# A change to a kernel

A Trainium2 kernel in raw Bass. Each change is traced through the code before it is run; then its result is given, and at the end why.

## The inputs

From the reference program:

~~~python
D_MODEL = 1024
BATCH = 1
SEQ = 512
DEPTH = 2
CHUNK = 64
HEAD_DIM = 64
NORM_EPS = 1e-6
D_FF = 2816
A_HEADS = 4
A_LEFT_CHUNKS = 8
A_REL_PAST = 128
A_REL_SIZE = CHUNK + A_REL_PAST
B_HEADS = 4
B_CONV = 4
C_Q_HEADS = 8
C_KV_HEADS = 2
C_WINDOW = 128
C_WINDOW_CHUNKS = C_WINDOW // CHUNK
ROPE_THETA = 10000.0
N_BRANCH = 3
N_ADA = 9
A_W = A_HEADS * HEAD_DIM
B_W = B_HEADS * HEAD_DIM
C_QW = C_Q_HEADS * HEAD_DIM
C_KVW = C_KV_HEADS * HEAD_DIM
IN_SIZES = (A_W, A_W, A_W, 3 * B_W, B_W, B_HEADS, B_HEADS, C_QW, C_KVW, C_KVW, N_BRANCH * D_MODEL)
IN_TOTAL = 3 * A_W + 4 * B_W + 2 * B_HEADS + C_QW + 2 * C_KVW + N_BRANCH * D_MODEL
F32 = jnp.float32
kernel_name = 'hybrid_chunk_causal_encoder_block'
_drawn_inputs = setup_inputs
def setup_inputs(seed: int = 0) -> dict:
    key = jax.random.key(seed)
    ks = jax.random.split(key, 24)
    def nrm(k, shape, scale):
        return jax.random.normal(k, shape, jnp.float32) * scale
    def gain(k, shape):
        return 1.0 + 0.05 * jax.random.normal(k, shape, jnp.float32)
    dt = jnp.exp(jax.random.uniform(ks[12], (DEPTH, B_HEADS), jnp.float32, math.log(1e-3), math.log(1e-1)))
    return {
        'x': nrm(ks[0], (BATCH, SEQ, D_MODEL), 1.0),
        'c': nrm(ks[1], (BATCH, D_MODEL), 1.0),
        'ada_w': nrm(ks[2], (DEPTH, D_MODEL, N_ADA * D_MODEL), 0.5 * D_MODEL ** -0.5),
        'ada_b': nrm(ks[3], (DEPTH, N_ADA * D_MODEL), 0.1),
        'ffn1_norm_g': gain(ks[4], (DEPTH, D_MODEL)),
        'ffn1_w_in': nrm(ks[5], (DEPTH, D_MODEL, 2 * D_FF), D_MODEL ** -0.5),
        'ffn1_w_out': nrm(ks[6], (DEPTH, D_FF, D_MODEL), D_FF ** -0.5),
        'mix_norm_g': gain(ks[7], (DEPTH, D_MODEL)),
        'mix_w_in': nrm(ks[8], (DEPTH, D_MODEL, IN_TOTAL), D_MODEL ** -0.5),
        'a_rel_bias': nrm(ks[9], (DEPTH, A_HEADS, A_REL_SIZE), 0.5),
        'b_conv_w': nrm(ks[10], (DEPTH, B_CONV, 3 * B_W), B_CONV ** -0.5),
        'b_a_log': jnp.log(jax.random.uniform(ks[11], (DEPTH, B_HEADS), jnp.float32, 1.0, 16.0)),
        'b_dt_bias': dt + jnp.log(-jnp.expm1(-dt)),
        'b_norm_g': gain(ks[13], (DEPTH, HEAD_DIM)),
        'c_sinks': nrm(ks[14], (DEPTH, C_Q_HEADS), 1.0),
        'w_up_a': nrm(ks[15], (DEPTH, A_W, D_MODEL), A_W ** -0.5),
        'w_up_b': nrm(ks[16], (DEPTH, B_W, D_MODEL), B_W ** -0.5),
        'w_up_c': nrm(ks[17], (DEPTH, C_QW, D_MODEL), C_QW ** -0.5),
        'mix_w_out': nrm(ks[18], (DEPTH, D_MODEL, D_MODEL), D_MODEL ** -0.5),
        'ffn2_norm_g': gain(ks[19], (DEPTH, D_MODEL)),
        'ffn2_w_in': nrm(ks[20], (DEPTH, D_MODEL, 2 * D_FF), D_MODEL ** -0.5),
        'ffn2_w_out': nrm(ks[21], (DEPTH, D_FF, D_MODEL), D_FF ** -0.5),
        'final_norm_g': gain(ks[22], (D_MODEL,)),
    }
def setup_inputs(seed=0):
    import zlib
    import numpy as np
    out = dict(_drawn_inputs(seed))
    spreads = {}
    factors = {'ffn1_norm_g': 5.019,
     'mix_norm_g': 3.318,
     'a_rel_bias': 3.478,
     'b_norm_g': 6.765,
     'c_sinks': 46.651,
     'ffn2_norm_g': 5.062}
    for name, (base, spread) in spreads.items():
        noise = np.random.default_rng([zlib.crc32(name.encode()), seed]).standard_normal(out[name].shape)
        drawn = base * np.exp(spread * noise) if base else spread * noise
        out[name] = jnp.asarray(drawn.astype(out[name].dtype))
    for name, factor in factors.items():
        out[name] = (out[name] * factor).astype(out[name].dtype)
    return out
~~~

## The kernel

This version passes the check below. Parts that the changes do not touch are left out, as marked.

~~~python
from contextlib import ExitStack
import numpy as np
import concourse.bass as bass
from concourse import mybir
F32 = mybir.dt.float32
F32R = mybir.dt.float32r
ALU = mybir.AluOpType
ACT = mybir.ActivationFunctionType
AX = mybir.AxisListType
P = 128
D_MODEL, SEQ, DEPTH = 1024, 512, 2
CHUNK, HEAD = 64, 64
D_FF = 2816
EPS = 1e-6
KD = D_MODEL // P
TT = SEQ // P
NCH = SEQ // CHUNK
F_HALF = (12, 10)
KMAX = max(F_HALF)
ADA_FIRST, ADA_LAYER, ADA_MAIN = 16, 72, 56
# ... lines 21 to 27 stand in the diff
M_C, M_A, M_IN = 8, 31, 44
U_UP, U_OUT = MIX + M_IN, MIX + M_IN + 8
NEG = -1e30
assert 2 * (sum(F_HALF) * P) == 2 * D_FF and U_OUT + 8 == 2 * SUB
# ... lines 32 to 39 left out
ACROSS_SLOTS, OWN_SLOTS = range(0, 6), range(6, 8)
# ... lines 41 to 43 left out
HALF = CHUNK // 2
# ... lines 45 to 50 left out
    def __init__(self, sem, per_layer, credit=0):
        self.sem, self.per_layer, self.credit = sem, per_layer, credit
    def at(self, layer, n):
        return layer * self.per_layer + (n + self.credit)
def encoder_kernel(nc, a, out):
    ctx = ExitStack()
    with ctx:
        base = [16512]
        def place(name, shape, dt, at=None):
# ... lines 60 to 68 left out
        uh = place("uh", [P, KD, SEQ], F32R)
        ul = place("ul", [P, KD, SEQ], F32R)
        RAW0 = base[0]
        raw = place("raw", [P, RAW, KMAX * P], F32)
        WH0 = base[0]
        wh = place("wh", [P, 2, KMAX * P], F32R)
        wl = place("wl", [P, 2, KMAX * P], F32R)
        ada_raw = place("ada_raw", [P, 2, KD * P], F32)
        ada_sum = place("ada_sum", [P, 6 * 24], F32)
        mod = place("mod", [P, 16], F32)
        gate_sum = place("gate_sum", [P, KD], F32)
        cond = place("cond", [P, KD * P], F32)
        ada_b = place("ada_b", [P, 6 * 24], F32)
        norm_g = place("norm_g", [P, 6, KD], F32)
        final_g = place("final_g", [P, KD], F32)
        scale_eff = place("scale_eff", [P, KD], F32)
        scale_0 = place("scale_0", [P, KD], F32)
# ... lines 86 to 89 left out
        eps = place("eps", [P, 3], F32)
        shift_out = place("shift_out", [P, 2], F32)
# ... lines 92 to 114 left out
        ab_T = place("ab_T", [P, SEQ], F32)
        gb = place("gb", [P, 2 * 8 * CHUNK], F32)
        warm = place("warm", [P, 2], F32)
# ... lines 118 to 124 stand in the diff
        silu_s = place("silu_s", [P, 2, SEQ], F32, A0 + 61440)
        hh = place("hh", [P, KMAX, SEQ], F32R, A0)
        hl = place("hl", [P, KMAX, SEQ], F32R, A0 + KMAX * 2048)
# ... lines 128 to 151 left out
        xn = [place(f"xn{d}", [P, SEQ], F32, tails[d]) for d in range(KD)]
# ... lines 153 to 162 left out
        PS = ctx.enter_context(nc.psum_tensor("PS", [P, 8, SEQ], F32))
# ... lines 164 to 167 left out
        def sig(name, per_layer=0, credit=0):
            return Signal(ctx.enter_context(nc.semaphore(name)), per_layer, credit)
        arrived = [sig(f"arrived{j}", 16 * UNITS // RAW) for j in range(RAW)]
        hi_ready = sig("hi_ready", UNITS, RAW)
        lo_ready = sig("lo_ready", UNITS, RAW)
        unit_done = sig("unit_done", UNITS, 2)
        yh_done = sig("yh_done")
        yl_done = sig("yl_done")
        ssq_all = sig("ssq_all")
        row_used = sig("row_used")
        shift_mm = sig("shift_mm")
        shift_done = sig("shift_done")
        scaled_out = sig("scaled_out")
# ... lines 181 to 183 left out
        cond_in = sig("cond_in")
        cond_done = sig("cond_done")
        layer_in = sig("layer_in", 16 * 5)
# ... lines 187 to 192 stand in the diff
        ada0_in = [sig(f"ada0_in{j}") for j in range(ADA_LOTS)]
        ada_in = [sig(f"ada_in{j}") for j in range(2)]
        ada_step = sig("ada_step", ADA_LAYER, ADA_FIRST)
# ... lines 196 to 200 left out
        norm_mm = sig("norm_mm", 3)
        rstd_mm = sig("rstd_mm", 3)
        root_done = sig("root_done", 3)
        rstd_done = sig("rstd_done", 3)
        t_done = sig("t_done", 24)
        uh_done = sig("uh_done", 24)
        ul_done = sig("ul_done", 24)
        silu_done = sig("silu_done", 44, 2)
# ... lines 209 to 212 left out
        sq_done = sig("sq_done", 24)
        ssq_done = sig("ssq_done", 18)
# ... lines 215 to 301 left out
        def half_columns(m, lv, which, slots=range(8)):
            return m[:, slots[0]:slots[-1] + 1, :].rearrange("p s (b two w) -> p (s b) two w", two=2, w=2 ** lv)[:, :, which, :]
        def half_bank(bank, lv, slots=range(8), at=0):
            return PS[:, bank, at + slots[0] * HALF:at + (slots[-1] + 1) * HALF].rearrange("p (b w) -> p b w", w=2 ** lv)
        def u_made(q, lv, late=False):
            return U_STEPS * q + (2 * lv + late if 0 < lv < LEVELS - 1 else U_STEPS if lv else 1)
        def u_ready(q, lv):
# ... lines 309 to 314 stand in the diff
            return (0, 16, 24)[sub] + (8 * half if sub != 1 else 0) + d
        @block.sync
        def _(e):
# ... lines 318 to 324 left out
            e.dma_start(norm_g[:, :, :], a["norm_g"]).then_inc(consts_in.sem, 16)
            def ada_lot(lot):
                e.dma_start(ada0[:, lot, :, :, :], a["ada_first"][lot]).then_inc(ada0_in[lot].sem, 16)
            def load(l, m, j, src, K, norms=0):
                if norms and j < 2:
                    e.wait_ge(shift_mm.sem, norms)
                n = l * UNITS + (4 * m + j + 1)
                e.wait_ge(hi_ready.sem, n)
                e.wait_ge(lo_ready.sem, n)
                e.dma_start(raw[:, j, 0:K * P], src).then_inc(arrived[j].sem, 16)
            for l in range(DEPTH):
                def ffn(first, name):
                    m0 = first // RAW
                    for half, F in enumerate(F_HALF):
# ... lines 339 to 357 stand in the diff
                        m0 += F // 2
                        with e.Fori(0, 2) as i:
                            for j in range(4):
                                load(l, m0 + i, j, a[f"{name}_out{half}"][l * 8 + 4 * i + j], F)
# ... lines 362 to 368 left out
                e.dma_start(small[:, :], a["small"][l]).then_inc(layer_in.sem, 16)
                for j in range(4):
# ... lines 371 to 377 stand in the diff
                with e.Fori(0, 2) as i:
                    for j in range(4):
                        load(l, U_OUT // RAW + i, j, a["mix_out"][l * 8 + 4 * i + j], KD)
                ffn(2 * SUB, "ffn2")
# ... lines 382 to 387 left out
        def _(e):
# ... lines 389 to 396 left out
                e.dma_start(ada_raw[:, j, :], a["ada_w"][u]).then_inc(ada_in[j].sem, 16)
# ... lines 398 to 406 left out
            def spread_rows(l):
# ... lines 408 to 415 left out
                for c in range(2):
                    half = slice(64 * c, 64 * c + 64)
# ... lines 418 to 437 left out
        def _(e):
            def unit(l, n, j, K, bank, xh, xl, waits=None, ks=None, used=False):
                ks = range(K) if ks is None else ks
                if ks[0] == 0:
                    e.wait_ge(lo_ready.sem, n + (1 + RAW))
                for k in ks:
                    if waits is not None:
                        waits(k)
                    for w, v in ((wh, xh), (wh, xl), (wl, xh)):
                        mm = e.matmul(PS[:, bank, :], w[:, j % 2, k * P:(k + 1) * P], v[:, k, :],
                                      start=(k == 0 and w is wh and v is xh), stop=(k == K - 1 and w is wl))
                    if used and k < K - 1:
                        mm.then_inc(row_used.sem, 1)
                if ks[-1] == K - 1:
                    mm.then_inc(unit_done.sem, 1)
            def first_sums(k):
                e.wait_ge(ada0_in[k].sem, 16)
                if k >= 2:
                    e.wait_ge(ada_step.sem, 2 * (k - 1))
                for kt in range(KD):
                    for h in range(4):
# ... lines 459 to 484 stand in the diff
                                  start=True, stop=True)
                mm.then_inc(rstd_mm.sem, 1)
            def token_sums(v, first, last):
                for t in range(TT):
                    for g in range(4):
                        mm = e.matmul(PS[32 * g:32 * g + 32, 6, t:t + 1], v[:, t * P + 32 * g:t * P + 32 * g + 32],
# ... lines 491 to 502 stand in the diff
                mm.then_inc(norm_mm.sem, 1)
                unit(l, n, 0, KD, banks[0], yh, yl, row_there, range(3, 5))
                e.wait_ge(rstd_done.sem, rstd_done.at(l, s + 1))
                spread()
# ... lines 507 to 519 stand in the diff
                    e.wait_ge(uh_done.sem, uh_done.at(l, 8 * s + k + 1))
                    e.wait_ge(ul_done.sem, ul_done.at(l, 8 * s + k + 1))
                unit(l, n + 2, 2, KD, bank, uh, ul, row_there)
            def settle():
                e.sem_inc(settled.sem, 1)
            def norm(l, s):
                e.wait_ge(ssq_done.sem, ssq_done.at(l, 6 * (s + 1)))
                token_sums(ssq[:, :], True, False)
# ... lines 528 to 540 stand in the diff
                for half, F in enumerate(F_HALF):
                    def in_unit(i, j):
                        n = l * UNITS + 4 * i + (n0 + j)
                        f = l * 44 + 2 * i + (base_f + F_HALF[0] * half + j // 2)
                        e.wait_ge((h_done if j % 2 else silu_done).sem, f + 1)
                        unit(l, n, j, KD, (0, 2, 1, 3)[j], uh, ul)
# ... lines 547 to 558 stand in the diff
                            in_unit(i, j)
                    n0 += 2 * F
                    fs = base_f + (F_HALF[0] if half == 0 else 22)
                    with e.Fori(0, 2) as i:
                        for j in range(4):
                            n = l * UNITS + 4 * i + (n0 + j)
                            e.wait_ge(x_done.sem, l * 40 + 4 * i + (out_index(l, s, half, j) + 1))
# ... lines 566 to 570 left out
            def mixing(l):
# ... lines 572 to 578 left out
                def gates(quarters):
                    for _ in range(quarters):
                        g, part = divmod(at_quarter[0], 4)
# ... lines 582 to 600 left out
                for m in range(3, 9):
# ... lines 602 to 610 left out
                    if m == 7:
                        e.wait_ge(tables_in.sem, 16 * 10)
                        e.wait_ge(ab_copied.sem, ab_copied.at(l, 1))
                        for t in range(TT):
                            for g in range(4):
                                c0 = t * P + 32 * g
# ... lines 617 to 938 left out
                def out_unit(d):
# ... lines 940 to 949 left out
                    e.wait_ge(lo_ready.sem, n + (1 + RAW))
                    for k in range(KD):
                        mm = e.matmul(PS[:, 7, :], wl[:, 1, k * P:(k + 1) * P], uh[:, k, :], start=False, stop=k == KD - 1)
                    mm.then_inc(unit_done.sem, 1)
                for d in range(KD):
                    out_unit(d)
            e.wait_ge(mean_in.sem, 16)
# ... lines 957 to 963 stand in the diff
                ffn(l, 2, 2 * SUB)
            norm(DEPTH, 0)
        def steps(e, l, first, count, K, nxt, split, use, to_norm=False, deferred=None):
            bodies, m0 = count // 4, first // 4
            def body(i, last):
                for j in range(4):
                    if last and to_norm and j == 3:
                        pass
                    elif j < 2:
                        split(l, m0, i, j + 2, K)
                    elif not last:
                        split(l, m0 + 1, i, j - 2, K)
                    elif nxt is not None:
                        split(l, m0 + 1, i, j - 2, nxt)
                    use(i, j)
            peeled = 1 if deferred is not None or bodies == 2 else 0
            if deferred is not None:
                deferred()
                split(l, m0 + 1, 0, 0, K)
                use(0, 0)
                use(0, 1)
                split(l, m0 + 1, 0, 1, K)
                use(0, 2)
                use(0, 3)
            elif peeled:
                body(0, False)
            if bodies > 2:
                with e.Fori(peeled, bodies - 1) as i:
                    body(i, False)
            body(bodies - 1, True)
        @block.scalar
        def _(e):
            def split(l, m0, i, j, K):
                e.wait_ge(arrived[j].sem, l * (16 * UNITS // RAW) + 16 * i + 16 * (m0 + 1))
                e.wait_ge(unit_done.sem, l * UNITS + 4 * i + (4 * m0 + j + 1))
                e.activation(wh[:, j % 2, 0:K * P], raw[:, j, 0:K * P], ACT.Copy).then_inc(hi_ready.sem, 1)
            def multiplied(l, n, i=0):
                e.wait_ge(unit_done.sem, l * UNITS + 4 * i + (n + 3))
            def square(l, s, d):
                if d >= 3:
                    e.wait_ge(ssq_done.sem, ssq_done.at(l, 6 * (s + 1) + d - 2))
                e.activation(ssq[:, :] if d == 0 else sq[:, d % 2, :], x[:, d, :], ACT.Square).then_inc(sq_done.sem, 1)
            def scaled(l, s, d):
                if d == 0:
                    e.wait_ge(mods_done.sem, mods_done.at(l, s + 1))
                e.activation(scaled_rows(s)[0][:, d, :], x[:, d, :], ACT.Identity, scale=scale_eff[:, d:d + 1],
                             bias=eps[:, 2:3]).then_inc(yh_done.sem, 1)
            def root(l, s):
# ... lines 1012 to 1018 stand in the diff
                e.activation(h32[:, 1, :], PS[:, 6, :], ACT.Copy).then_inc(rstd_kept.sem, 1)
                split(l, n // 4, 0, 2, KD)
                for k in range(KD):
                    if k < KD - 1:
                        e.wait_ge(row_used.sem, (KD - 1) * q + k + 1)
                    else:
                        multiplied(l, n + 1)
                    e.wait_ge(t_done.sem, t_done.at(l, 8 * s + k + 1))
                    e.activation(uh[:, k, :], t_buf[:, k % 4, :], ACT.Identity, bias=mod[:, k:k + 1])\
                        .then_inc(uh_done.sem, 1)
                split(l, n // 4, 0, 3, KD)
            def ffn(l, s, first, last):
                base_f = 22 * (s // 2)
                for half, F in enumerate(F_HALF):
                    f0 = base_f + F_HALF[0] * half
                    def use_in(i, j):
# ... lines 1035 to 1044 stand in the diff
                        else:
# ... lines 1046 to 1052 stand in the diff
                        if half == 1:
                            d = 4 * i + j
                            if d == 1:
                                e.activation(warm[:, 0:1], eps[:, 0:1], ACT.Sqrt)
                            e.wait_ge(x_done.sem, x_done.at(l, out_index(l, s, half, d) + 1))
# ... lines 1058 to 1065 left out
            def mixing(l):
                e.wait_ge(layer_in.sem, layer_in.at(l, 80))
                def ahead(n):
                    split(l, (n + 2) // 4, 0, (n + 2) % 4, KD)
# ... lines 1070 to 1076 stand in the diff
                    multiplied(l, MIX + m)
                    e.activation(dst, PS[:, bank, :], ACT.Silu if m in (6, 7) else ACT.Copy).then_inc(in_done.sem, 1)
                def projected_a(i):
                    multiplied(l, MIX + M_A + i)
                    e.activation(pc[:, i, :], PS[:, 7, :], ACT.Copy).then_inc(in_done.sem, 1)
# ... lines 1082 to 1195 left out
                for t in range(TT):
# ... lines 1197 to 1200 left out
                    for h in range(8):
                        score = PS[:, 2 * (t % 2) + h // 4, (h % 4) * P:(h % 4 + 1) * P] if t else sco[:, h, cols]
                        e.activation(sco[:, h, cols], score, ACT.Exp, scale=HEAD ** -0.5 if t else 1.0,
                                     bias=mx[:, 16 + h:17 + h], accum_out=mx[:, 32 + h:33 + h])
# ... lines 1205 to 1238 left out
                for t in range(TT):
                    w = (t + 1) * P
                    e.wait_ge(negmax_done.sem, negmax_done.at(l, 4 + t + 1))
                    for h in range(4):
                        sh = sco[:, 2 * h:2 * h + 2, :].rearrange("p a n -> p (a n)")
                        last = e.activation(sh[:, 0:w], sh[:, 0:w], ACT.Exp, bias=mx[:, 16 + h:17 + h],
# ... lines 1245 to 1257 left out
                def sigmoids(d):
                    e.wait_ge(gate_back[d % 2].sem, gate_back[d % 2].at(l, 48 * (d // 2 + 1)))
                    for b in range(3):
                        last = e.activation(g_in[d % 2][b][:, :], g_in[d % 2][b][:, :], ACT.Sigmoid)
# ... lines 1262 to 1282 left out
            e.sem_inc(hi_ready.sem, RAW)
            e.wait_ge(cond_k_in.sem, 16)
            e.activation(cond_k[:, :], cond_k[:, :], ACT.Silu).then_inc(cond_done.sem, 1)
            for d in range(KD):
                e.wait_ge(x_in[d // 2].sem, 16)
                square(0, -1, d)
# ... lines 1289 to 1313 stand in the diff
                ffn(l, 0, 0, False)
                norm(l, 1, SUB)
                mixing(l)
# ... lines 1317 to 1320 left out
        def _(e):
            TTo, TS, STT = e.tensor_tensor, e.tensor_scalar, e.scalar_tensor_tensor
            def split(l, m0, i, j, K):
                e.wait_ge(hi_ready.sem, l * UNITS + 4 * i + (4 * m0 + j + 1 + RAW))
                TTo(wl[:, j % 2, 0:K * P], raw[:, j, 0:K * P], wh[:, j % 2, 0:K * P], ALU.subtract)\
                    .then_inc(lo_ready.sem, 1)
            def multiplied(l, n, i=0):
                e.wait_ge(unit_done.sem, l * UNITS + 4 * i + (n + 3))
            def add_square(l, s, d, every=False):
                if d == 0 or (d == KD - 1 and not every):
                    return
                e.wait_ge(sq_done.sem, sq_done.at(l, 8 * (s + 1) + d + 1))
                if d >= 2:
                    e.wait_ge(ssq_done.sem, ssq_done.at(l, 6 * (s + 1) + d - 1))
# ... lines 1335 to 1341 stand in the diff
            def inverse_root(l, s):
                e.wait_ge(root_done.sem, root_done.at(l, s + 1))
                e.reciprocal(rstd_tok[:, :], root_tok[:, :]).then_inc(rstd_done.sem, 1)
            def shift_and_scale(l, s):
                e.wait_ge(ada_step.sem, ada_step.at(l, (0, 32, 56)[s]))
                q, v = bass.ds(l * 3 + s, 1), bass.ds(l * 72 + 24 * s, 16)
                TTo(mod[:, :], ada_sum[:, v], ada_b[:, v], ALU.add).then_inc(mod_done.sem, 1)
# ... lines 1349 to 1353 left out
            def norm(l, s, n):
                q = norm_index(l, s)
                scaled_lo(l, s, KD - 1)
                inverse_root(l, s)
                split(l, n // 4, 0, 1, KD)
                e.wait_ge(rstd_kept.sem, q + 1)
                def scaled(k):
                    if k >= 4:
                        e.wait_ge(ul_done.sem, ul_done.at(l, 8 * s + k - 3))
                    STT(out=t_buf[:, k % 4, :], in0=x[:, k, :], scalar=scale_eff[:, k:k + 1], in1=h32[:, 1, :],
                        op0=ALU.mult, op1=ALU.mult).then_inc(t_done.sem, 1)
                for k in range(4):
                    scaled(k)
                split(l, n // 4, 0, 2, KD)
                for k in range(KD):
                    e.wait_ge(uh_done.sem, uh_done.at(l, 8 * s + k + 1))
                    STT(out=ul[:, k, :], in0=t_buf[:, k % 4, :], scalar=mod[:, k:k + 1], in1=uh[:, k, :],
                        op0=ALU.add, op1=ALU.subtract).then_inc(ul_done.sem, 1)
# ... lines 1372 to 1378 stand in the diff
                        accum_out=shift_out[:, j:j + 1]).then_inc(shift_done.sem, 1)
            def times_root(l, n, banks, dsts):
                for j in range(2):
                    multiplied(l, n + j)
                    TTo(dsts[j], h32[:, 1, :], PS[:, banks[j], :], ALU.mult).then_inc(scaled_out.sem, 1)
            def ada_unit(l, pair, j, u):
                e.wait_ge(ada_in[j].sem, l * (16 * ADA_LAYER // 2) + 16 * pair + 16)
                STT(out=ada_raw[:, j, :], in0=ada_raw[:, j, :], scalar=1.0, in1=cond[:, :], op0=ALU.mult, op1=ALU.mult,
                    accum_out=ada_sum[:, bass.ds(u, 1)]).then_inc(ada_step.sem, 1)
# ... lines 1388 to 1399 left out
            def residual(l, s, half, d, bank):
                STT(out=x[:, d, :], in0=PS[:, bank, :], scalar=gate_eff[:, d:d + 1], in1=x[:, d, :],
                    op0=ALU.mult, op1=ALU.add).then_inc(x_done.sem, 1)
            def ffn(l, s, first, last):
                base_f = 22 * (s // 2)
                for half, F in enumerate(F_HALF):
                    f0 = base_f + F_HALF[0] * half
                    def use_in(i, j):
                        if j % 2 == 0:
                            return
                        f = l * 44 + 2 * i + (f0 + j // 2)
# ... lines 1411 to 1419 stand in the diff
                                .then_inc(h_done.sem, 1)
                        e.wait_ge(hh_done.sem, f + 1)
                        slot = bass.ds(2 * i + j // 2, 1)
                        TTo(hl[:, slot, :].rearrange("p a n -> p (a n)"), h32[:, j // 2, :],
                            hh[:, slot, :].rearrange("p a n -> p (a n)"), ALU.subtract).then_inc(hl_done.sem, 1)
                        if s == 0:
                            for b in range(2):
# ... lines 1427 to 1436 stand in the diff
                    next_norm = (l, 1) if s == 0 else (l + 1, 0)
                    to_norm = half == 1 and next_norm[0] < DEPTH
# ... lines 1439 to 1453 left out
            def mixing(l):
# ... lines 1455 to 1792 left out
                for d in range(KD):
# ... lines 1794 to 1797 left out
                    for b in (2, 1):
                        e.wait_ge(up_part.sem, up_part.at(l, 2 * d + 3 - b))
                        last = TTo(up_m[:, b, :], g_in[d % 2][b][:, :], PS[:, 3 * (d % 2) + b, :], ALU.mult)
# ... lines 1801 to 1830 left out
            e.wait_ge(consts_in.sem, 16 * 6)
            STT(out=scale_0[:, :], in0=ada_b[:, KD:2 * KD], scalar=1.0, in1=norm_g[:, 0, :], op0=ALU.add, op1=ALU.mult)\
                .then_inc(mod_done.sem, 1)
# ... lines 1834 to 1870 stand in the diff
                    norm(l, 0, 0)
                ffn(l, 0, 0, False)
                norm(l, 1, SUB)
# ... lines 1874 to 1881 left out
def _units(w, cols):
    L, K, _ = w.shape
# ... lines 1884 to 1888 left out
def _layout(i):
    f32 = np.float32
    L = DEPTH
    i = {k: np.asarray(v) for k, v in i.items()}
# ... lines 1893 to 1900 stand in the diff
    o["ada_b"] = _cols(i["ada_b"].reshape(6 * 3 * D_MODEL))
    o["norm_g"] = _cols(np.stack([i["ffn1_norm_g"], i["mix_norm_g"], i["ffn2_norm_g"]], 1).reshape(6, D_MODEL))
    o["final_g"] = _cols(i["final_norm_g"])
    F = D_FF // P
# ... lines 1905 to 1967 left out
~~~

## The check

Each version is built for the chip and then run in the instruction-level simulator with its race detector on. The run must end, and the outputs must be finite and agree with the reference within bounds. A version can fail by a data race, a semaphore race, a deadlock, NaN or inf, wrong values, a read of memory that it has not written, or a refusal by the build. The simulator fills memory that was never written with NaN and refuses most reads of bytes that still belong to an earlier tile.

## Change 1, to the kernel above

~~~diff
--- before.py
+++ after.py
@@ -21,7 +21,6 @@
 ADA_LOTS = KD
 RAW = 4
 UNITS = 180
-LAG = 3
 WAKE = 32
 SUB = 60
 MIX = SUB
@@ -118,7 +117,6 @@
         gate_hold = place("gate_hold", [P, SEQ], F32)
         ssq = place("ssq", [P, SEQ], F32)
         sq = place("sq", [P, 2, SEQ], F32)
-        first_t = [gate_hold[:, :], ssq[:, :], sq[:, 0, :], sq[:, 1, :]]
         sq_h = place("sq_h", [P, 2, SEQ], F32R, A0 + 49152)
         sq_l = place("sq_l", [P, 2, SEQ], F32R, A0 + 53248)
         h32 = place("h32", [P, 2, SEQ], F32, A0 + 57344)
@@ -187,6 +185,7 @@
         x_in = [sig(f"x_in{j}") for j in range(KD // 2)]
         xn_done = sig("xn_done")
         first_mods = sig("first_mods")
+        first_scale = sig("first_scale")
         cond_k_in = sig("cond_k_in")
         mean_in = sig("mean_in")
         ada0_mm = sig("ada0_mm")
@@ -309,6 +308,8 @@
             return u_made(q, lv - 1, lv > 1)
         def norm_index(l, s):
             return 3 * l + s - 1
+        def stage_index(l, s):
+            return 3 * l + s
         def scaled_rows(s):
             return (hh, hl) if s == 2 else (uh, ul)
         def out_index(l, sub, half, d):
@@ -339,19 +340,14 @@
                         start = l == 0 and first == 0 and half == 0
                         if start:
                             for j in range(4):
-                                if j < 2:
-                                    ada_lot(j)
-                                elif j == 2:
-                                    for lot in range(2, ADA_LOTS):
-                                        if lot == 4:
-                                            e.dma_start(cond[:, :], a["c"].broadcast_to([P, KD * P]))\
-                                                .then_inc(cond_in.sem, 16)
-                                        ada_lot(lot)
+                                for lot in ((0,), (1,), (2, 3, 4, 5), (6, 7))[j]:
+                                    ada_lot(lot)
                                 load(0, 0, j, a[name + "_in"][j], KD)
+                            e.dma_start(cond[:, :], a["c"].broadcast_to([P, KD * P])).then_inc(cond_in.sem, 16)
                         elif half == 0:
                             for j in range(4):
                                 load(l, m0, j, a[name + "_in"][l * 44 + j], KD)
-                        norms = 0 if half or start else norm_index(l, first // SUB) + 1
+                        norms = 0 if half else stage_index(l, first // SUB) + 1
                         with e.Fori(1 - half, F // 2) as i:
                             for j in range(4):
                                 load(l, m0 + i, j, a[name + "_in"][l * 44 + F_HALF[0] * 2 * half + 4 * i + j], KD, norms)
@@ -371,7 +367,7 @@
                     load(l, MIX // RAW, j, a["mix_in"][l * 44 + j], KD)
                 with e.Fori(1, 11) as i:
                     for j in range(4):
-                        load(l, MIX // RAW + i, j, a["mix_in"][l * 44 + 4 * i + j], KD, norm_index(l, 1) + 1)
+                        load(l, MIX // RAW + i, j, a["mix_in"][l * 44 + 4 * i + j], KD, stage_index(l, 1) + 1)
                 with e.Fori(0, 2) as i:
                     for j in range(4):
                         load(l, U_UP // RAW + i, j, a["mix_up"][l * 8 + 4 * i + j], KD)
@@ -459,26 +455,6 @@
                         mm = e.matmul(PS[32 * h:32 * h + 32, 4 + k % 2, 0:CHUNK], cond_k[:, kt:kt + 1].broadcast_to([P, 32]),
                                       ada0[:, k, kt, h, :], start=(kt == 0), stop=(kt == KD - 1))
                 mm.then_inc(ada0_mm.sem, 1)
-            def first_pair(l, n, banks, s):
-                for step in range(KD + LAG):
-                    if (l, s) == (0, 0) and 1 <= step < KD - 1:
-                        first_sums(step + 1)
-                    for j, k, terms in ((0, step, 0), (1, step - LAG, None), (0, step, 1)):
-                        if not 0 <= k < KD:
-                            continue
-                        if k == 0:
-                            e.wait_ge(lo_ready.sem, n + (j + 1 + RAW))
-                        if j == 0:
-                            e.wait_ge(uh_done.sem, uh_done.at(l, 8 * s + k + 1))
-                        for w, v in ((wh, uh), (wl, uh), (wh, ul)):
-                            if j == 0 and (v is ul) != terms:
-                                continue
-                            if j == 0 and v is ul:
-                                e.wait_ge(ul_done.sem, ul_done.at(l, 8 * s + k + 1))
-                            mm = e.matmul(PS[:, banks[j], :], w[:, j, k * P:(k + 1) * P], v[:, k, :],
-                                          start=(k == 0 and w is wh and v is uh), stop=(k == KD - 1 and v is ul))
-                        if k == KD - 1 and terms != 0:
-                            mm.then_inc(unit_done.sem, 1)
             def spread():
                 for t in range(TT):
                     mm = e.matmul(PS[:, 6, t * P:(t + 1) * P], rstd_tok[:, t:t + 1].broadcast_to([P, P]), ident[:, :],
@@ -491,12 +467,52 @@
                                       ones_mean[:, 0:1], start=first and t == 0, stop=last and t == TT - 1,
                                       skip_group_check=True)
                 return mm
+            def shift_sums():
+                for k in range(KD):
+                    for h in range(4):
+                        c0 = k * P + HALF * h
+                        mm = e.matmul(PS[32 * h:32 * h + 32, 7, 0:2 * HALF].rearrange("p (a n) -> p a n", a=2),
+                                      mod[:, k:k + 1].broadcast_to([P, 32]), raw[:, 0:2, c0:c0 + HALF],
+                                      start=(k == 0), stop=(k == KD - 1))
+                mm.then_inc(shift_mm.sem, 1)
+            def opening_units(banks):
+                def row_there(k):
+                    e.wait_ge(yh_done.sem, k + 1)
+                    e.wait_ge(yl_done.sem, k + 1)
+                def rows(j, pair):
+                    unit(0, j, j, KD, banks[j], uh, ul, None if j else row_there, range(2 * pair, 2 * pair + 2), j == 1)
+                e.wait_ge(ssq_done.sem, ssq_done.at(0, 0))
+                token_sums(ssq[:, :], True, False)
+                e.wait_ge(sq_done.sem, sq_done.at(0, 0))
+                mm = token_sums(sq[:, 1, :], False, True)
+                mm.then_inc(norm_mm.sem, 1)
+                e.wait_ge(cond_done.sem, 1)
+                first_sums(0)
+                e.wait_ge(rstd_done.sem, rstd_done.at(0, 1))
+                spread()
+                first_sums(1)
+                rows(0, 0)
+                rows(0, 1)
+                first_sums(2)
+                rows(1, 0)
+                first_sums(3)
+                rows(0, 2)
+                rows(1, 1)
+                first_sums(4)
+                rows(0, 3)
+                rows(1, 2)
+                first_sums(5)
+                rows(1, 3)
+                first_sums(6)
+                first_sums(7)
+                e.wait_ge(first_mods.sem, ADA_LOTS // 2)
+                shift_sums()
             def first_units(l, n, banks, s):
-                q = norm_index(l, s)
+                q, r = norm_index(l, s), stage_index(l, s)
                 yh, yl = scaled_rows(s)
                 def row_there(k):
-                    e.wait_ge(yh_done.sem, 8 * q + k + 1)
-                    e.wait_ge(yl_done.sem, 8 * q + k + 1)
+                    e.wait_ge(yh_done.sem, 8 * r + k + 1)
+                    e.wait_ge(yl_done.sem, 8 * r + k + 1)
                 unit(l, n, 0, KD, banks[0], yh, yl, row_there, range(0, 3))
                 e.wait_ge(ssq_all.sem, q + 1)
                 mm = token_sums(ssq[:, :], True, True)
@@ -507,13 +523,7 @@
                 unit(l, n, 0, KD, banks[0], yh, yl, row_there, range(5, KD))
                 unit(l, n + 1, 1, KD, banks[1], yh, yl, None, range(0, 4), True)
                 e.wait_ge(mods_done.sem, mods_done.at(l, s + 1))
-                for k in range(KD):
-                    for h in range(4):
-                        c0 = k * P + HALF * h
-                        mm = e.matmul(PS[32 * h:32 * h + 32, 7, 0:2 * HALF].rearrange("p (a n) -> p a n", a=2),
-                                      mod[:, k:k + 1].broadcast_to([P, 32]), raw[:, 0:2, c0:c0 + HALF],
-                                      start=(k == 0), stop=(k == KD - 1))
-                mm.then_inc(shift_mm.sem, 1)
+                shift_sums()
                 unit(l, n + 1, 1, KD, banks[1], yh, yl, None, range(4, KD), True)
             def third_unit(l, n, s, bank):
                 def row_there(k):
@@ -528,13 +538,8 @@
                 e.wait_ge(sq_done.sem, sq_done.at(l, 8 * (s + 1)))
                 mm = token_sums(sq[:, 1, :], False, True)
                 mm.then_inc(norm_mm.sem, 1)
-                if (l, s) == (0, 0):
-                    e.wait_ge(cond_done.sem, 1)
-                    first_sums(0)
                 e.wait_ge(rstd_done.sem, rstd_done.at(l, s + 1))
                 spread()
-                if (l, s) == (0, 0):
-                    first_sums(1)
             def ffn(l, s, first):
                 base_f = 22 * (s // 2)
                 n0 = first
@@ -547,12 +552,11 @@
                     if half == 0:
                         e.wait_ge(h_done.sem, h_done.at(l, base_f - 1))
                         if (l, s) == (0, 0):
-                            first_pair(l, l * UNITS + n0, (0, 2), s)
-                            in_unit(0, 2)
+                            opening_units((0, 2))
                         else:
                             first_units(l, l * UNITS + n0, (0, 2), s)
-                            e.wait_ge(silu_done.sem, silu_done.at(l, base_f))
-                            third_unit(l, l * UNITS + n0, s, 1)
+                        e.wait_ge(silu_done.sem, silu_done.at(l, base_f))
+                        third_unit(l, l * UNITS + n0, s, 1)
                         in_unit(0, 3)
                     with e.Fori(1 - half, F // 2) as i:
                         for j in range(4):
@@ -957,7 +961,6 @@
             for _ in range(WAKE):
                 e.matmul(PS[:, 3, 0:P], ones_mean[:, :], ones_mean[:, :], start=True, stop=True)
             e.wait_ge(consts_in.sem, 16 * 6)
-            norm(0, 0)
             for l in range(DEPTH):
                 ffn(l, 0, 0)
                 mixing(l)
@@ -1012,7 +1015,7 @@
                 e.wait_ge(norm_mm.sem, norm_mm.at(l, s + 1))
                 e.activation(root_tok[:, :], PS[:, 6, 0:TT], ACT.Sqrt, bias=eps[:, 0:1]).then_inc(root_done.sem, 1)
             def norm(l, s, n):
-                q = norm_index(l, s)
+                q = stage_index(l, s)
                 split(l, n // 4, 0, 1, KD)
                 root(l, s)
                 e.wait_ge(rstd_mm.sem, rstd_mm.at(l, s + 1))
@@ -1035,10 +1038,11 @@
                         multiplied(l, first + j, i)
                         f = l * 44 + 2 * i + (f0 + j // 2)
                         if apart and isinstance(i, int) and (i, j) == (0, 0):
-                            e.wait_ge(scaled_out.sem, 2 * norm_index(l, s) + 1)
-                            e.wait_ge(shift_done.sem, 2 * norm_index(l, s) + 2)
-                            e.activation(silu_s[:, 0, :], silu_s[:, 0, :], ACT.Silu, bias=shift_out[:, 0:1])\
-                                .then_inc(silu_done.sem, 1)
+                            if not opens:
+                                e.wait_ge(scaled_out.sem, 2 * norm_index(l, s) + 1)
+                            e.wait_ge(shift_done.sem, 2 * stage_index(l, s) + 2)
+                            e.activation(silu_s[:, 0, :], PS[:, 0, :] if opens else silu_s[:, 0, :], ACT.Silu,
+                                         bias=shift_out[:, 0:1]).then_inc(silu_done.sem, 1)
                         elif j % 2 == 0:
                             e.wait_ge(h_done.sem, f + 1)
                             e.activation(silu_s[:, j // 2, :], PS[:, j // 2, :], ACT.Silu).then_inc(silu_done.sem, 1)
@@ -1046,7 +1050,7 @@
                             e.wait_ge(h_done.sem, f + 3)
                             dst = hh[:, bass.ds(2 * i + j // 2, 1), :].rearrange("p a n -> p (a n)")
                             e.activation(dst, h32[:, j // 2, :], ACT.Copy).then_inc(hh_done.sem, 1)
-                    apart = half == 0 and (l, s) != (0, 0)
+                    apart, opens = half == 0, (l, s) == (0, 0)
                     steps(e, l, first, 2 * F, KD, F, split, use_in, False, (lambda: None) if apart else None)
                     first += 2 * F
                     def use_out(i, j):
@@ -1070,7 +1074,7 @@
                 def project(m, dst, bank):
                     if m < 2:
                         e.wait_ge(scaled_out.sem, 2 * norm_index(l, 1) + m + 1)
-                        e.wait_ge(shift_done.sem, 2 * norm_index(l, 1) + 2)
+                        e.wait_ge(shift_done.sem, 2 * stage_index(l, 1) + 2)
                         e.activation(dst, dst, ACT.Identity, bias=shift_out[:, m:m + 1]).then_inc(in_done.sem, 1)
                         return
                     ahead(MIX + m)
@@ -1289,25 +1293,31 @@
             e.wait_ge(consts_in.sem, 16 * 6)
             e.activation(warm[:, 0:1], eps[:, 0:1], ACT.Sqrt)
             root(0, 0)
-            def first_row(k):
-                e.wait_ge(first_mods.sem, 2 * k + 2)
+            def scaled_row(k):
+                e.wait_ge(first_scale.sem, k // 2 + 1)
                 e.wait_ge(xn_done.sem, k + 1)
-                if k >= 4:
-                    e.wait_ge(ul_done.sem, k - 3)
-                e.activation(uh[:, k, :], xn[k][:, :], ACT.Identity, scale=scale_eff[:, k:k + 1], bias=mod[:, k:k + 1])\
-                    .then_inc(uh_done.sem, 1)
-                e.activation(first_t[k % 4], xn[k][:, :], ACT.Identity, scale=scale_eff[:, k:k + 1],
-                             bias=mod[:, k:k + 1]).then_inc(t_done.sem, 1)
+                e.activation(uh[:, k, :], xn[k][:, :], ACT.Identity, scale=scale_eff[:, k:k + 1], bias=eps[:, 2:3])\
+                    .then_inc(yh_done.sem, 1)
+            def shifted_row(k):
+                if k < KD - 1:
+                    e.wait_ge(row_used.sem, k + 1)
+                else:
+                    multiplied(0, 1)
+                e.wait_ge(t_done.sem, k + 1)
+                e.activation(uh[:, k, :], xn[k][:, :], ACT.Copy).then_inc(uh_done.sem, 1)
             split(0, 0, 0, 0, KD)
-            first_row(0)
-            first_row(1)
+            for k in range(4):
+                scaled_row(k)
             split(0, 0, 0, 1, KD)
-            for k in range(2, KD):
-                first_row(k)
-                if k == 5:
-                    e.wait_ge(cond_in.sem, 16)
-                    e.activation(cond[:, :], cond[:, :], ACT.Silu).then_inc(cond_done.sem, 1)
+            for k in range(4, KD):
+                scaled_row(k)
+            split(0, 0, 0, 2, KD)
+            for k in range(KD):
+                shifted_row(k)
             e.sem_inc(mods_done.sem, 1)
+            split(0, 0, 0, 3, KD)
+            e.wait_ge(cond_in.sem, 16)
+            e.activation(cond[:, :], cond[:, :], ACT.Silu).then_inc(cond_done.sem, 1)
             for l in range(DEPTH):
                 if l:
                     norm(l, 0, 0)
@@ -1335,7 +1345,7 @@
                 TTo(ssq[:, :], ssq[:, :], sq[:, d % 2, :], ALU.add)\
                     .then_inc((ssq_done if d < KD - 1 else ssq_all).sem, 1)
             def scaled_lo(l, s, d):
-                e.wait_ge(yh_done.sem, 8 * norm_index(l, s) + d + 1)
+                e.wait_ge(yh_done.sem, 8 * stage_index(l, s) + d + 1)
                 yh, yl = scaled_rows(s)
                 STT(out=yl[:, d, :], in0=x[:, d, :], scalar=scale_eff[:, d:d + 1], in1=yh[:, d, :],
                     op0=ALU.mult, op1=ALU.subtract).then_inc(yl_done.sem, 1)
@@ -1372,7 +1382,9 @@
                     if k + 4 < KD:
                         scaled(k + 4)
                 split(l, n // 4, 0, 3, KD)
-                e.wait_ge(shift_mm.sem, q + 1)
+                shift_columns(l, s)
+            def shift_columns(l, s):
+                e.wait_ge(shift_mm.sem, stage_index(l, s) + 1)
                 for j in range(2):
                     c = slice(j * HALF, (j + 1) * HALF)
                     STT(out=pick[:, c], in0=PS[:, 7, c], scalar=1.0, in1=ident_q[:, :], op0=ALU.mult, op1=ALU.mult,
@@ -1411,9 +1423,10 @@
                         multiplied(l, first + j, i)
                         e.wait_ge(silu_done.sem, f + 3)
                         if apart and isinstance(i, int) and (i, j) == (0, 1):
-                            e.wait_ge(scaled_out.sem, 2 * norm_index(l, s) + 2)
-                            e.wait_ge(shift_done.sem, 2 * norm_index(l, s) + 2)
-                            STT(out=h32[:, 0, :], in0=h32[:, 0, :], scalar=shift_out[:, 1:2], in1=silu_s[:, 0, :],
+                            if not opens:
+                                e.wait_ge(scaled_out.sem, 2 * norm_index(l, s) + 2)
+                            e.wait_ge(shift_done.sem, 2 * stage_index(l, s) + 2)
+                            STT(out=h32[:, 0, :], in0=PS[:, 2, :] if opens else h32[:, 0, :], scalar=shift_out[:, 1:2], in1=silu_s[:, 0, :],
                                 op0=ALU.add, op1=ALU.mult).then_inc(h_done.sem, 1)
                         else:
                             TTo(h32[:, j // 2, :], silu_s[:, j // 2, :], PS[:, 2 + j // 2, :], ALU.mult)\
@@ -1427,10 +1440,12 @@
                                 ada_main(l, 2 * i + (j // 2 + 16 * half), b)
                         elif half == 0:
                             ada_next(l, i + ADA_MAIN // 2, j // 2)
-                    apart = half == 0 and (l, s) != (0, 0)
+                    apart, opens = half == 0, (l, s) == (0, 0)
                     n = first
-                    steps(e, l, first, 2 * F, KD, F, split, use_in, False,
-                          (lambda: times_root(l, n, (0, 2), (silu_s[:, 0, :], h32[:, 0, :]))) if apart else None)
+                    def roots():
+                        if not opens:
+                            times_root(l, n, (0, 2), (silu_s[:, 0, :], h32[:, 0, :]))
+                    steps(e, l, first, 2 * F, KD, F, split, use_in, False, roots if apart else None)
                     first += 2 * F
                     if half == 0:
                         gate_mods(l, s)
@@ -1834,37 +1849,79 @@
             e.wait_ge(mod_done.sem, 1)
             inverse_root(0, 0)
             def first_sums(k):
+                scales = k < ADA_LOTS // 2
+                d = 2 * (k % (ADA_LOTS // 2))
                 e.wait_ge(ada0_mm.sem, k + 1)
                 for part in range(2):
-                    v = KD * part + k
+                    v = KD * scales + d + part
                     STT(out=ada0[:, k, 0, part, 0:HALF], in0=PS[:, 4 + k % 2, part * HALF:(part + 1) * HALF], scalar=1.0,
                         in1=ident_q[:, :], op0=ALU.mult, op1=ALU.mult, accum_out=ada_sum[:, v:v + 1])\
                         .then_inc(ada_step.sem, 1)
                 e.wait_ge(ada_step.sem, 2 * k + 2)
-                TTo(mod[:, k:k + 1], ada_sum[:, k:k + 1], ada_b[:, k:k + 1], ALU.add).then_inc(first_mods.sem, 1)
-                STT(out=scale_eff[:, k:k + 1], in0=ada_sum[:, KD + k:KD + k + 1], scalar=norm_g[:, 0, k:k + 1],
-                    in1=scale_0[:, k:k + 1], op0=ALU.mult, op1=ALU.add).then_inc(first_mods.sem, 1)
+                if not scales:
+                    TTo(mod[:, d:d + 2], ada_sum[:, d:d + 2], ada_b[:, d:d + 2], ALU.add).then_inc(first_mods.sem, 1)
+                    return
+                for part in range(2):
+                    v = d + part
+                    last = STT(out=scale_eff[:, v:v + 1], in0=ada_sum[:, KD + v:KD + v + 1], scalar=norm_g[:, 0, v:v + 1],
+                               in1=scale_0[:, v:v + 1], op0=ALU.mult, op1=ALU.add)
+                last.then_inc(first_scale.sem, 1)
             def normed(k):
                 TTo(xn[k][:, :], x[:, k, :], PS[:, 6, :], ALU.mult).then_inc(xn_done.sem, 1)
             def first_lo(k):
+                e.wait_ge(yh_done.sem, k + 1)
+                e.wait_ge(first_scale.sem, k // 2 + 1)
+                STT(out=ul[:, k, :], in0=xn[k][:, :], scalar=scale_eff[:, k:k + 1], in1=uh[:, k, :], op0=ALU.mult,
+                    op1=ALU.subtract).then_inc(yl_done.sem, 1)
+            def shifted(k):
+                e.wait_ge(first_mods.sem, k // 2 + 1)
+                e.wait_ge(yl_done.sem, k + 1)
+                TS(xn[k][:, :], xn[k][:, :], scale_eff[:, k:k + 1], mod[:, k:k + 1], ALU.mult, ALU.add).then_inc(t_done.sem, 1)
+            def shifted_lo(k):
                 e.wait_ge(uh_done.sem, k + 1)
-                e.wait_ge(t_done.sem, k + 1)
-                TTo(ul[:, k, :], first_t[k % 4], uh[:, k, :], ALU.subtract).then_inc(ul_done.sem, 1)
+                TTo(ul[:, k, :], xn[k][:, :], uh[:, k, :], ALU.subtract).then_inc(ul_done.sem, 1)
             split(0, 0, 0, 0, KD)
-            first_sums(0)
             e.wait_ge(rstd_mm.sem, 1)
             normed(0)
+            normed(1)
+            first_sums(0)
+            normed(2)
+            first_lo(0)
+            normed(3)
+            first_lo(1)
             first_sums(1)
-            normed(1)
-            first_lo(0)
-            normed(2)
-            first_lo(1)
+            normed(4)
+            first_lo(2)
+            normed(5)
+            first_lo(3)
             split(0, 0, 0, 1, KD)
-            for k in range(2, KD):
-                first_sums(k)
-                if k + 1 < KD:
-                    normed(k + 1)
-                first_lo(k)
+            first_sums(2)
+            normed(6)
+            first_lo(4)
+            normed(7)
+            first_lo(5)
+            first_sums(3)
+            first_lo(6)
+            first_lo(7)
+            first_sums(4)
+            shifted(0)
+            shifted(1)
+            first_sums(5)
+            shifted(2)
+            shifted(3)
+            split(0, 0, 0, 2, KD)
+            for k in range(4):
+                shifted_lo(k)
+            first_sums(6)
+            shifted(4)
+            shifted(5)
+            first_sums(7)
+            shifted(6)
+            shifted(7)
+            for k in range(4, KD):
+                shifted_lo(k)
+            shift_columns(0, 0)
+            split(0, 0, 0, 3, KD)
             e.wait_ge(cond_done.sem, 2)
             for l in range(DEPTH):
                 if l:
@@ -1893,8 +1950,8 @@
     o = {}
     o["x"] = _cols(i["x"].reshape(SEQ, D_MODEL)).transpose(0, 2, 1)
     o["c"] = i["c"].reshape(1, D_MODEL)
-    first = i["ada_w"][0, :, 0:2 * D_MODEL].reshape(KD, P, 2, KD, 4, HALF)
-    o["ada_first"] = np.ascontiguousarray(first.transpose(3, 1, 0, 4, 2, 5)).reshape(KD, P, KD, 4, CHUNK)
+    first = i["ada_w"][0, :, 0:2 * D_MODEL].reshape(KD, P, 2, KD // 2, 2, 4, HALF)[:, :, ::-1]
+    o["ada_first"] = np.ascontiguousarray(first.transpose(2, 3, 1, 0, 5, 4, 6)).reshape(KD, P, KD, 4, CHUNK)
     o["ident_q"] = np.tile(np.eye(HALF, dtype=f32), (4, 1))
     o["c_k"] = _cols(i["c"].reshape(D_MODEL))
     o["ada_w"] = np.ascontiguousarray(i["ada_w"].transpose(0, 2, 1)).reshape(-1, P, D_MODEL)
~~~

### Trace

1. Hunks in order.
- LAG and `first_t` go. `first_scale` and `stage_index(l, s) = 3*l + s` are added.
- sync: the order of `ada_lot` and `cond` loads changes, and `norms` now counts stages, so raw slots 0 and 1 wait on `shift_mm` in the opening too.
- TensorE: `first_pair` goes; `shift_sums` (bank 7, raw, mod) and `opening_units` (banks 0, 2, 4 to 7) come. `first_units` uses r for yh/yl. The (0, 0) parts of `norm` go, `ffn` calls `opening_units` and then `third_unit`, and the call `norm(0, 0)` goes.
- ScalarE: `norm` uses the stage for `row_used`. `use_in` takes bank 0 directly when `opens`. `project` changes its `shift_done` count. `first_row` becomes `scaled_row` and `shifted_row`.
- VectorE: `scaled_lo` counts by stage, `shift_columns` is split out, and `use_in` takes bank 2 when `opens`. The opening has `first_lo`, `shifted` and `shifted_lo`.
- Host: `ada_first` is regrouped, with scale lots first and two d per lot.

2. Host layout against use. The part axis is reversed, so lots 0 to 3 hold scales and 4 to 7 shifts. After the transpose each lot is [P, kt, 4 quarters, 2 d, 32]. `scales = k < 4`, `d = 2*(k % 4)`, `v = KD*scales + d + part`. Lot 1 gives ada_sum columns 10 and 11, which are scales for d = 2 and 3. Lot 5 gives columns 2 and 3. The columns agree.

3. Does the opening deadlock? `scaled_row(k)` needs `first_scale` k//2+1, thus lot k//2.
- First trip: VectorE runs normed(0), normed(1), first_sums(0). TensorE issued first_sums(0) before `spread`, so lot 0 is there. first_lo(0) and first_lo(1) follow, giving yl 2, which rows(0, 0) wants.
- Middle: rows(0, 1) wants yl 4. first_lo(2) and (3) need lot 1, which TensorE issued before any rows. TensorE first_sums(2) wants `ada_step` 2, already given. rows(1, 0) wants the low half of unit 1, and VectorE splits it before its first_sums(2). rows(0, 2) wants yl 6, and first_lo(5) sits before VectorE first_sums(3).
- Last: rows(0, 3) wants yl 8, which needs lot 3, issued earlier by TensorE. TensorE first_sums(7) wants `ada_step` 12, from lots 0 to 5. VectorE first_sums(6) follows shifted_lo(0..3), which need uh_done 4, which need row_used 4. The first four rows of unit 1 are used in rows(1, 0) and rows(1, 1), both before TensorE first_sums(4). No cycle shows.

4. Stage counts. In the opening `row_used` rises by 7 (k = 0..6 with `used = j == 1`), yh and yl by 8, shift_mm by 1, shift_done by 2. Stage 1 then asks for row_used 7*1+k+1, yh 8+d+1, shift_mm 2, shift_done 4. `scaled_out` and `rstd_kept` are not raised in the opening and keep `norm_index`. They agree.

5. Overwrites of uh. `shifted_row(k)` writes uh[k] after row_used k+1, or after unit 1 at k = 7. MATMULs complete in program order, by the Trainium skill's page on TensorE. Unit 0's use of row k was issued before unit 1's: rows(0, 0) and rows(0, 1) precede rows(1, 0), and rows(0, 2) precedes rows(1, 1) and so on. `t_done` from `shifted(k)` waits for yl_done, so the old uh has been read by `first_lo`. ul[k] is overwritten by `shifted_lo(k)` after uh_done, which lies behind row_used. These close.

6. PSUM operands. The opened STT reads one PSUM tensor, PS[:, 2, :], with silu_s in SBUF, so VectorE has only one PSUM input. ScalarE reads bank 0 after `multiplied`. Both are legal.

7. The waits of the removed `norm(0, 0)`. The old call ran `e.wait_ge(ssq_done.sem, ssq_done.at(l, 6 * (s + 1)))` with l = s = 0: value 6. Its second wait was `sq_done.at(l, 8 * (s + 1))`: value 8. The new `opening_units` writes `e.wait_ge(ssq_done.sem, ssq_done.at(0, 0))` and `e.wait_ge(sq_done.sem, sq_done.at(0, 0))`. Are these the same numbers through a credit?
The definitions are `sig("sq_done", 24)` and `sig("ssq_done", 18)`, so the credit is the default 0. `at` returns `layer * self.per_layer + (n + self.credit)`, which is 0 + 0 = 0 for both. Both waits hold at the start.

8. Is 0 perhaps the right count for the opening? The first squares are `square(0, -1, d)`. The one at d = 0 writes ssq, the others sq[d % 2], and each raises sq_done, giving 8. `add_square` at stage -1 skips d = 0 and, without `every`, d = 7; d = 1..6 raise ssq_done to 6. Its waits `sq_done.at(l, 8 * (s + 1) + d + 1)` give d+1 at s = -1, so these counts start from 0. The last norm, `norm(DEPTH, 0)`, asks 36 + 6 = 42, which equals 6 plus two layers of 18. So 6 and 8 are the true counts and 0 waits for none of them.

9. Does something else order `token_sums(ssq[:, :], True, False)`? Before it TensorE waits on `mean_in` 16, on `consts_in` 96, and in `ffn` on h_done.at(0, -1). The first two are DMA completions of constants. The x tiles arrive on their own `x_in` semaphores. The h_done signal's declaration and its starting credit are left out; the printed raises of h_done are in `use_in`, long after the opening. A starting credit there would be a buffer credit, not a signal that the sums are finished. `cond_done` is waited only after both token sums, and rstd_done comes from their result. No printed line waits for the squares or adds.

10. What does TensorE then touch? It reads ssq while ScalarE's square(0, -1, 0) and VectorE's six in-place adds write it, and reads sq[:, 1, :] while ScalarE writes it for d = 1, 3, 5, 7. Nothing orders these pairs. The engines run in parallel and synchronise only through semaphores, as the Trainium skill's architecture page states. If TensorE is early, it also meets never-written bytes, which are NaN; if in the middle, it meets a partial sum.

11. Remaining places. `shift_sums` reads raw slots 0 and 1, whose reloads wait shift_mm 1 through `norms = stage_index + 1`. `cond` is used in Silu after `cond_in`, and cond_done 2 is waited by VectorE before the layers. `third_unit` waits uh_done and ul_done 1..8 for l = s = 0. `silu_done.at(0, 0)` is 2, its credit. These close. The overlap of xn with other buffers lies in left-out lines.

12. Weighing. The two waits that fell to 0 leave ssq and sq[1] reads unordered against their writers on every schedule. Reading unwritten NaN, or wrong values, depends on how late the x loads are against the constants. The unordered access is certain and is met at the first token sum, before any other effect of the change. The forecast is a data race on ssq between TensorE and VectorE or ScalarE.

Verdict before the run: it fails with a data race (chance of passing: 4 in 100).

### Result

The version failed with a data race.

~~~text
RaceCondition: Single-core race (core 0)
READ(ssq_98) without proper synchronization with prior op WRITE(ssq_98) which is DVE instruction #6, but this READ is only synchronized with DVE instructions through #0.
Prior Instruction I-13691 : DVE TensorTensor wait:S[ssq_done]>=5 out=[dt.float32@ssq_98_set:[[512, 128], [1, 512]]] in=[dt.float32@ssq_98_set:[[512, 128], [1, 512]], dt.float32@sq_99_set:[[1024, 128], [1, 512]]] op=AluOpType.add  update:S[ssq_done]++1
Current Instruction I-1772 :  PE Matmult wait:S[ssq_done]>=0 out=[dt.float32@PS_set+3072:[[4096, 32], [1, 1]]] in=[dt.float32@ones_mean_68_set:[[128, 128], [1, 1]], dt.float32@ssq_98_set:[[512, 128], [1, 32]]] start_tensor_calc=True stop_tensor_calc=False tile_size=(128, 32) tile_position=(0, 0) 
~~~

## Trying a fix

Steps 7 and 8 found this: `ssq_done.at(0, 0)` is the message's `wait:S[ssq_done]>=0` on the PE Matmult, while the prior DVE add waits for 5 and raises `ssq_done` to 6. The same slip stands in `sq_done.at(0, 0)`. The opening needs counts 6 and 8.

~~~diff
--- before.py
+++ after.py
@@ -482,7 +482,7 @@
                 def rows(j, pair):
                     unit(0, j, j, KD, banks[j], uh, ul, None if j else row_there, range(2 * pair, 2 * pair + 2), j == 1)
-                e.wait_ge(ssq_done.sem, ssq_done.at(0, 0))
+                e.wait_ge(ssq_done.sem, ssq_done.at(0, 6))
                 token_sums(ssq[:, :], True, False)
-                e.wait_ge(sq_done.sem, sq_done.at(0, 0))
+                e.wait_ge(sq_done.sem, sq_done.at(0, 8))
                 mm = token_sums(sq[:, 1, :], False, True)
                 mm.then_inc(norm_mm.sem, 1)
~~~

Six adds raise `ssq_done` to 6 and eight squares raise `sq_done` to 8, all before either engine needs anything from the token sums, so the waits order every writer and add no cycle. The printed counts of `row_used`, `yl_done`, `first_mods` and `shift_mm` also agree. The remaining risk is a second fault hidden behind the early stop, above all the longer life of `xn`, whose places rest on left-out lines. Chance of passing: 84 in 100.

The patched version passed the check.

The run confirms that counts 6 and 8 let the opening end with right values in the simulator; the patched version was not run on a chip. The patch cures the fault, adds no more order than the token sums need, and gives up no part of the change. That the adds precede VectorE's need of the sums rests on left-out lines. No run tested the `sq_done` hunk alone. The printed lines show no further place to mend.

## Why change 1 failed

A wait orders a reader only behind the increments it counts and what is ordered before them, and a wait for at least 0 counts none. `ssq_done` and `sq_done` have no credit, so `Signal.at(0, 0)` gives 0 for both, and the token sums in `opening_units` start behind no square or add. The Trainium skill's architecture page states that engines run in parallel and synchronise only through semaphores.

Before the change, `norm(0, 0)` protected both sums with `6 * (s + 1)` and `8 * (s + 1)`. A chip would be harmed too, since TensorE could sum an unfinished `ssq` or `sq`.

The trace in hindsight. Step 7 decided it, by evaluating both waits to 0; steps 8 to 10 hold as well, with the true counts and the unordered readers. The race on `sq[:, 1, :]` was not reported; the patched version orders that read with `at(0, 8)`.

Step 9 rested partly on the left-out `h_done` declaration; the message's synchronisation with DVE only through #0 settles that it did not order the adds. The pass of the patched version supports steps 3 to 6 in the simulator: no deadlock, stage-count or operand fault appeared there.

To carry over. When a wait is copied from a parameterised helper into a special-case function, evaluate its target number, credit included, and check that it counts every increment the reader depends on. A target of 0 orders nothing, and a target that is too low leaves out the last writers unless something else orders them.
